# A change to a kernel

A Trainium2 kernel in Tile for eight cores. Each change is traced through the code before it is run; then its result is given, and at the end why.

## The inputs

From the reference program:

~~~python
D_MODEL = 1024
BATCH = 1
SEQ = 1024
DEPTH = 1
CHUNK = 64
Q_BLOCK = 128
PLE_DIM = 256
GDN_HEADS = 4
GDN_DK = 128
GDN_DV = 128
GDN_CONV = 4
MLA_HEADS = 4
MLA_NOPE = 128
MLA_ROPE = 64
MLA_V = 128
MLA_Q_LORA = 384
MLA_KV_LORA = 256
ROPE_THETA = 10000.0
D_FF = 2816
FFN_CONV = 3
ALPHA = (2.0 * DEPTH) ** 0.25
BETA = (8.0 * DEPTH) ** -0.25
NORM_EPS = 1e-6
GDN_QK = GDN_HEADS * GDN_DK
GDN_VW = GDN_HEADS * GDN_DV
D_IN = 2 * GDN_QK + 2 * GDN_VW + 2 * GDN_HEADS + MLA_Q_LORA + MLA_KV_LORA + MLA_ROPE
D_MIX = GDN_VW + MLA_HEADS * MLA_V
kernel_name = "hybrid_gdn_mla_convffn_deepnorm"
_drawn_inputs = setup_float32
def setup_float32(seed: int = 0) -> dict:
    key = jax.random.key(0)
    ks = jax.random.split(key, 24)
    f32 = jnp.float32
    L = DEPTH
    def nrm(k, shape, scale):
        return jax.random.normal(k, shape, f32) * scale
    dt = jnp.exp(jax.random.uniform(ks[5], (L, GDN_HEADS), f32, math.log(1e-3), math.log(1e-1)))
    return {
        "x": nrm(ks[0], (BATCH, SEQ, D_MODEL), 1.0),
        "p": nrm(ks[1], (L, BATCH, SEQ, PLE_DIM), 1.0),
        "w_in": nrm(ks[2], (L, D_MODEL, D_IN), D_MODEL ** -0.5),
        "gdn_conv_w": nrm(ks[3], (L, GDN_CONV, 2 * GDN_QK + GDN_VW), GDN_CONV ** -0.5),
        "gdn_a_log": jnp.log(jax.random.uniform(ks[4], (L, GDN_HEADS), f32, 1.0, 16.0)),
        "gdn_dt_bias": dt + jnp.log(-jnp.expm1(-dt)),
        "gdn_norm_g": 1.0 + nrm(ks[6], (L, GDN_DV), 0.02),
        "mla_q_norm_g": 1.0 + nrm(ks[7], (L, MLA_Q_LORA), 0.02),
        "mla_w_q_up": nrm(ks[8], (L, MLA_Q_LORA, MLA_HEADS * (MLA_NOPE + MLA_ROPE)), MLA_Q_LORA ** -0.5),
        "mla_kv_norm_g": 1.0 + nrm(ks[9], (L, MLA_KV_LORA), 0.02),
        "mla_w_kv_up": nrm(ks[10], (L, MLA_KV_LORA, MLA_HEADS * (MLA_NOPE + MLA_V)), MLA_KV_LORA ** -0.5),
        "w_out": nrm(ks[11], (L, D_MIX, D_MODEL), BETA * D_MIX ** -0.5),
        "ln1_g": 1.0 + nrm(ks[12], (L, D_MODEL), 0.02),
        "ln1_b": nrm(ks[13], (L, D_MODEL), 0.02),
        "ffn_w_up": nrm(ks[14], (L, D_MODEL, 2 * D_FF), D_MODEL ** -0.5),
        "ffn_conv_w": nrm(ks[15], (L, FFN_CONV, 2 * D_FF), FFN_CONV ** -0.5),
        "ffn_conv_b": nrm(ks[16], (L, 2 * D_FF), 0.01),
        "ffn_w_down": nrm(ks[17], (L, D_FF, D_MODEL), BETA * D_FF ** -0.5),
        "ple_w_gate": nrm(ks[18], (L, D_MODEL, D_MODEL), D_MODEL ** -0.5),
        "ple_b_gate": nrm(ks[19], (L, D_MODEL), 0.01),
        "ple_w_proj": nrm(ks[20], (L, PLE_DIM, D_MODEL), BETA * PLE_DIM ** -0.5),
        "ln2_g": 1.0 + nrm(ks[21], (L, D_MODEL), 0.02),
        "ln2_b": nrm(ks[22], (L, D_MODEL), 0.02),
    }
def setup_float32(seed=0):
    import zlib
    import numpy as np
    out = dict(_drawn_inputs(seed))
    spreads = {}
    factors = {'gdn_a_log': 2.87,
     'gdn_norm_g': 39.16,
     'mla_q_norm_g': 8.0,
     'mla_kv_norm_g': 8.0,
     'ln1_g': 2.844,
     'ln1_b': 2.722,
     'ffn_conv_b': 8.0,
     'ple_b_gate': 200.0,
     'ln2_g': 20.707,
     'ln2_b': 21.331}
    for name, (base, spread) in spreads.items():
        noise = np.random.default_rng([zlib.crc32(name.encode()), seed]).standard_normal(out[name].shape)
        drawn = base * np.exp(spread * noise) if base else spread * noise
        out[name] = __import__('jax').numpy.asarray(drawn.astype(out[name].dtype))
    for name, factor in factors.items():
        out[name] = (out[name] * factor).astype(out[name].dtype)
    return out
def setup_inputs():
    return {k: jnp.asarray(v).astype(jnp.bfloat16) for k, v in setup_float32(0).items()}
~~~

## The kernel

This version passes the check below. Parts that the changes do not touch are left out, as marked.

~~~python
import ml_dtypes
import numpy as np
import concourse.bass as bass
from concourse import mybir
from concourse.libnrt import PhysicalAddress, get_dma_mask_from_physical, logical_to_physical_core_id
F32 = mybir.dt.float32
BF = mybir.dt.bfloat16
ALU = mybir.AluOpType
ACT = mybir.ActivationFunctionType
AX = mybir.AxisListType
RG = [list(range(8))]
ALPHA = 2.0**0.25
EPS = 1e-6
BIG = 1e30
SC = 192.0**-0.5
DUMP = None
KB = 1024
def input_shard_spec():
    return {"p": (None, None, ("core_a", "core_b", "hbm"), None)}
def _bf(a):
    return np.ascontiguousarray(a).astype(ml_dtypes.bfloat16)
def _tables():
    i = np.arange(128)
    t, s = i[:, None], i[None, :]
    blk = lambda n: (t // n) == (s // n)
    mats = [np.eye(128)]
    mats.append((t <= s) * 1.0)
    mats.append(np.where(s >= t, 0.0, -BIG))
    mats.append((blk(8) & (s > t)) * 1.0)
    mats.append((blk(8) & (s < t)) * 1.0)
    for n in (8, 16, 32, 64):
        mats.append((blk(2 * n) & (t // n % 2 == 0) & (s // n % 2 == 1)) * -1.0)
    constb = _bf(np.concatenate(mats, 1))
    inv = 10000.0 ** (-np.arange(0, 64, 2, dtype=np.float64) / 64)
    ang = np.arange(1024)[:, None] * inv[None, :]
    cos, sin = np.cos(ang), np.sin(ang)
    ropet = np.concatenate([cos, sin], 1).astype(np.float32)
    ct = np.concatenate([cos, cos], 1).T.reshape(64, 8, 128).transpose(1, 0, 2)
    st = np.concatenate([-sin, sin], 1).T.reshape(64, 8, 128).transpose(1, 0, 2)
    ropef = np.concatenate([ct, st], 1).reshape(8 * 128, 128).astype(np.float32)
    key_chunk = np.arange(1024) // 64
    mk = np.zeros((8, 2, 1024))
    for c in range(8):
        for r in range(2):
            mk[c, r] = np.where(key_chunk <= 2 * c + r, 0.0, -BIG)
    ind = np.zeros((2, 4, 128))
    ind[0, :, :64] = 1
    ind[1, :, 64:] = 1
    sel = np.zeros((8, 128, 9))
    for c in range(8):
# ... lines 51 to 54 left out
class _Region:
    def __init__(self, pool, base, end):
        self.pool, self.at, self.end = pool, base, end
    def tile(self, shape, dtype, name, bufs=1):
        n = 4 if dtype == F32 else 2
        for d in shape[1:]:
            n *= d
        n = (n + 31) // 32 * 32
        off = self.at
        self.at += n * bufs
        assert self.at <= self.end, (name, self.at, self.end)
        return self.pool.tile(shape, dtype, name=name, offset=off, bufs=bufs), off
def kernel(tc, ins, outs):
    nc = tc.nc
    V, S, G, T = nc.vector, nc.scalar, nc.gpsimd, nc.tensor
    ins = {k: v[tuple(slice(None) for _ in v.shape)] for k, v in ins.items()}
    I = {k: v[0] for k, v in ins.items()}
# ... lines 72 to 74 left out
    def dump(name, ap):
        if DUMP is not None:
            DUMP(nc, name, ap)
    def mm(out, l, r, start, stop, **kw):
        return T.matmul(out, l, r, start=start, stop=stop, **kw)
    def bc(ap, axis, n):
        a = ap.unsqueeze(axis)
        sh = list(a.shape)
        sh[axis] = n
        return a.to_broadcast(sh)
    nosync = mybir.DependencyInfo(mybir.DependencyClass.NoSync, mybir.DependencyReason.DATA)
    def after(inst, prev):
        tc.add_manual_dep(inst.ins, prev.ins.name, nosync, reason="activation table order")
        return inst
    def last_send():
        return next(i.name for i in reversed(nc.cur_bb.bb.instructions) if type(i).__name__.startswith("InstRemoteDMABroadcast"))
    flat = lambda t: t[:].rearrange("p a b -> p (a b)")
    bulk = []
    def ld(dst, src, behind=None):
        i = nc.sync.dma_start(out=dst, in_=src)
        if behind is not None:
            tc.add_manual_dep(i.ins, behind, sync_dep, reason="leave the queue to the exchange")
        if len(bulk) >= 3:
            tc.add_manual_dep(i.ins, bulk[-3], sync_dep, reason="keep the queue short ahead of the exchanges")
        bulk.append(i.ins.name)
    with tc.sbuf_pool(name="sb", bufs=1) as pool, tc.psum_pool(name="psA", bufs=4) as psA, tc.psum_pool(
        name="psB", bufs=1
    ) as psB:
        def bankA():
            return psA.tile([128, 512], F32, name="bankA")
        def bankB():
            return psB.tile([128, 512], F32, name="bankB", bufs=4, offset=0)
        def tbankA():
            return psA.tile([128, 8, 128], BF, name="tbankA", tag="bankA")
        def tbankB():
            return psB.tile([128, 8, 128], BF, name="tbankB", tag="bankB", bufs=4, offset=0)
# ... lines 111 to 115 left out
        RA = _Region(pool, oA, oB)
        A = lambda shape, dt, name: RA.tile(shape, dt, name)[0]
        x_t = A([128, 1024], BF, "x_t")
        cb = A([128, 9, 128], BF, "cb")
        sel = A([128, 9], F32, "sel")
        colsE = A([128, 48], F32, "colsE")
# ... lines 122 to 127 left out
        eps_c = A([128, 1], F32, "eps_c")
        mhalf = A([128, 4], F32, "mhalf")
        fold = A([128, 64], BF, "fold")
        ident = cb[:, 0, :]
        Uinc = cb[:, 1, :]
        at = lambda shape, dt, name, off: pool.tile(shape, dt, name=name, offset=off)
        WUP = [128, 8, 2, 256]
# ... lines 135 to 144 left out
        def load_wup(j, off=None, behind=None):
            if off is not None:
                wup[j] = at(WUP, BF, f"wup{j}", off)
            for g in range(2):
                c0 = g * 2816 + j * 256
                ld(wup[j][:, :, g, :], I["ffn_w_up"][:, c0 : c0 + 256].rearrange("(k p) n -> p k n", p=128), behind)
        def load_wdn(j, behind=None):
            wdn[j] = at([128, 2, 1024], BF, f"wdn{j}", oE + (j + (j > 4)) * 4 * KB)
            ld(wdn[j][:], I["ffn_w_down"][j * 256 : (j + 1) * 256, :].rearrange("(k p) n -> p k n", p=128), behind)
        eG1, eG2, eM, eC = oE, oE + 31 * KB, oE + 54 * KB, oE + 86 * KB
        R1, R2, RM, RC = (
            _Region(pool, eG1, eG2),
            _Region(pool, eG2, eM),
# ... lines 158 to 160 left out
        G1 = lambda shape, dt, name, bufs=1: R1.tile(shape, dt, name, bufs)[0]
        G2 = lambda shape, dt, name, bufs=1: R2.tile(shape, dt, name, bufs)[0]
        M = lambda shape, dt, name, bufs=1: RM.tile(shape, dt, name, bufs)[0]
        C = lambda shape, dt, name, bufs=1: RC.tile(shape, dt, name, bufs)[0]
        Q4 = [128, 4, 128]
        V.memset(ones[:], 1.0)
        V.memset(eps_c[:], EPS)
        V.memset(mhalf[:], -0.5)
        i_set6a = S.preload_act_table_set("natural_log_exp_and_others")
        diag_, oDiag = RC.tile([128, 6144], BF, "diag")
# ... lines 171 to 173 left out
        halo, oHalo = RM.tile([3, 1024], BF, "halo")
        def load_win(tl, a, b, t0=0):
            ld(tl[:, :, t0 : t0 + b - a], I["w_in"][:, a:b].rearrange("(k p) n -> p k n", p=128))
# ... lines 177 to 183 left out
        KR = M([66, 1024], BF, "KR")
        nc.sync.dma_start(out=x_t[:], in_=I["x"][bass.ds(pid * 128, 128), :])
        nc.sync.dma_start(out=cb[:, 0, :], in_=constb_h[:, 0:128])
        nc.sync.dma_start(out=w_b8[:], in_=I["w_in"][:, 2048:2056].rearrange("(k p) n -> p k n", p=128))
        nc.sync.dma_start(out=rowsE[:], in_=I["gdn_conv_w"].rearrange("t (c f) -> (t c) f", f=128))
        nc.sync.dma_start(out=halo[:], in_=I["x"][bass.ds((pid * 128 + 1021) % 1024, 3), :])
        nc.sync.dma_start(out=sel[:], in_=sel_h[bass.ds(pid * 128, 128), :])
        load_win(w_k, 512, 1024)
        nc.sync.dma_start(out=cb[:, 1:9, :], in_=constb_h[:, 128:1152].rearrange("p (a b) -> p a b", b=128))
        load_win(w_v, 1024, 1536)
        load_win(w_ab, 2056, 2760)
# ... lines 195 to 198 left out
        G.dma_start(out=ad[:, 0, :], in_=ins["gdn_a_log"].to_broadcast([128, 4]))
        G.dma_start(out=ad[:, 1, :], in_=ins["gdn_dt_bias"].to_broadcast([128, 4]))
        G.dma_start(out=rowsF[0:3, :], in_=ins["mla_q_norm_g"].rearrange("o (c f) -> (o c) f", f=128))
        G.dma_start(out=rowsF[3:5, :], in_=ins["mla_kv_norm_g"].rearrange("o (c f) -> (o c) f", f=128))
        G.dma_start(out=rowsF[5:6, :], in_=ins["gdn_norm_g"])
        G.dma_start(out=rowsF[6:14, :], in_=ins["ln1_g"].rearrange("o (c f) -> (o c) f", f=128))
        G.dma_start(out=rowsF[14:22, :], in_=ins["ln1_b"].rearrange("o (c f) -> (o c) f", f=128))
# ... lines 206 to 208 left out
        w_pp, oPP = RM.tile([128, 2, 1024], BF, "w_pp")
# ... lines 210 to 216 left out
        def load_w_out(h, behind=None):
            ld(w_out[:, 4 * h : 4 * h + 4, :], I["w_out"][512 * h : 512 * h + 512, :].rearrange("(k p) n -> p k n", p=128), behind)
        def load_w_pg(h, behind=None):
            ld(w_pg[:, 4 * h : 4 * h + 4, :], I["ple_w_gate"][512 * h : 512 * h + 512, :].rearrange("(k p) n -> p k n", p=128), behind)
# ... lines 221 to 228 left out
        def warmup(n):
            warm = bankB()
            for _ in range(n):
                mm(warm[:, 0:128], ones[:], ones[:], True, True)
# ... lines 233 to 236 left out
        V.tensor_copy(xT[:, 0:4, 3:131], tb[:, 0:4, :])
        S.copy(xT[:, 4:8, 3:131], tb[:, 4:8, :])
        tc_ = tbankB()
        T.transpose(tc_[:, 0, 0:48], rowsE[:], cb[0:48, 0, 0:48])
        V.tensor_copy(colsE[:], tc_[:, 0, 0:48])
        th = tbankA()
        for k in range(8):
            T.transpose(th[:, k, 0:3], halo[:, k * 128 : (k + 1) * 128], cb[0:3, 0, 0:3])
        V.tensor_scalar(xT[:, :, 0:3], th[:, :, 0:3], sel[:, 8:9], None, ALU.mult)
        warmup(40)
        colsEb = C([128, 48], BF, "colsEb")
        V.tensor_copy(colsEb[:], colsE[:])
        def make_diag(base, eng):
            cw_ = colsEb[:].rearrange("p (j i) -> p i j", i=12)[:, base : base + 4, :]
            for d in range(4):
                eng.tensor_tensor(diag[:, base + d], bc(ident, 1, 4), bc(cw_[:, d, :], 2, 128), ALU.mult)
        make_diag(4, V)
        make_diag(8, G)
        make_diag(0, G)
        f512 = lambda name: pool.tile([128, 512], F32, name=name, tag="f512", offset=oF, bufs=3)
        oF = eG1 + 25 * KB
        def proj(base, wt, bank, grp, st):
            if grp[0] == 0:
                st["ps"] = bank()
            elif grp[0] == 3:
                st["ps"] = bank()
            ps = st["ps"]
            for d in grp:
                n = d % 3
# ... lines 266 to 269 left out
            if grp[-1] == 3:
                S.copy(pT[:, base + 3, :], ps[:, 0:131])
        def conv(base, bank, grp, st):
            if grp[0] == 0:
                st["cv"] = bank()
            cv = st["cv"]
            for d in grp:
                for j in range(4):
                    mm(cv[:, d * 128 : (d + 1) * 128], diag[:, base + d, j, :], pT[:, base + d, j : j + 128], j == 0, j == 3)
        def silu2_into(dst, src):
            t = f512("t")
            after(S.activation(t[:], src, ACT.Tanh, scale=0.5), i_set0)
            V.scalar_tensor_tensor(dst, t[:], 1.0, src, ALU.add, ALU.mult)
        kT = G1(Q4, BF, "kT")
        sk, sv, sq_ = {}, {}, {}
        ps_ab = bankB()
        for k in range(8):
            mm(ps_ab[:, 0:8], xT[:, k, 3:131], w_b8[:, k, :], k == 0, k == 7)
        ab = G1([128, 8], F32, "ab")
        V.tensor_tensor(ab[:, 0:4], ps_ab[:, 0:4], ad[:, 1, :], ALU.add)
        V.tensor_scalar(ab[:, 4:8], ps_ab[:, 4:8], -1.0, None, ALU.mult)
        nab = G1([128, 8], F32, "nab")
        V.scalar_tensor_tensor(nab[:], ab[:], -1.0, ab[:], ALU.mult, ALU.min)
        after(S.activation(nab[:], nab[:], ACT.Exp), i_set6a)
        S.activation(nab[:], nab[:], ACT.Ln, bias=1.0)
        sp = G1([128, 8], F32, "sp")
        V.scalar_tensor_tensor(sp[:], ab[:], 0.0, nab[:], ALU.max, ALU.add)
        ea = G1([128, 4], F32, "ea")
        i_ea = after(S.activation(ea[:], ad[:, 0, :], ACT.Exp), i_set6a)
        g = G1([128, 4], F32, "g")
        V.scalar_tensor_tensor(g[:], sp[:, 0:4], -1.0, ea[:], ALU.mult, ALU.mult)
        sb = G1([128, 4], F32, "sb")
        i_sb = S.activation(sb[:], sp[:, 4:8], ACT.Exp, scale=-0.5)
        ghl = G1([128, 2, 4], BF, "ghl")
        V.tensor_copy(ghl[:, 0, :], g[:])
        V.tensor_tensor(ghl[:, 1, :], g[:], ghl[:, 0, :], ALU.subtract)
        sbB = G1(Q4, BF, "sbB")
        V.tensor_copy(sbB[:], bc(sb[:], 2, 128))
        proj(4, w_k, bankA, (0, 1, 2), sk)
        proj(4, w_k, bankA, (3,), sk)
        gB = G1([128, 2, 4, 128], BF, "gB")
        ps_c = bankB()
        for n in range(2):
            mm(ps_c[:, 0:4], Uinc, ghl[:, n, :], n == 0, n == 1)
        for n in range(2):
            mm(ps_c[:, 4:8], ones[:], ghl[:, n, :], n == 0, n == 1)
        cc = G1([128, 8], F32, "cc")
        V.tensor_copy(cc[:], ps_c[:, 0:8])
        ngc = G1([128, 4], F32, "ngc")
        V.tensor_scalar(ngc[:], cc[:, 0:4], -1.0, None, ALU.mult)
        V.tensor_copy(gB[:].rearrange("p a b c -> p (a b) c"), bc(ghl[:].rearrange("p a b -> p (a b)"), 2, 128))
        ps_sb = bankB()
        for h in range(4):
# ... lines 323 to 328 left out
        for h in range(4):
            o = ps_rq[:, h * 128 : (h + 1) * 128]
            mm(o, gB[:, 0, h, :], Uinc, True, False)
            mm(o, gB[:, 1, h, :], Uinc, False, False)
            mm(o, ident, cb[:, 2, :], False, True)
        sq = G1(Q4, BF, "sq")
        V.tensor_tensor(sq[:], kT[:], kT[:], ALU.mult)
        proj(8, w_v, bankB, (0,), sv)
# ... lines 337 to 343 left out
        V.tensor_tensor(ksb[:], ps_sb[:], flat(kT), ALU.mult)
        kp = G2(Q4, BF, "kp")
        V.tensor_tensor(flat(kp), ksb[:], rk[:], ALU.mult)
        Eq = G2(Q4, BF, "Eq")
        for h in range(4):
            after(S.activation(Eq[:, h, :], ps_rq[:, h * 128 : (h + 1) * 128], ACT.Exp, bias=ngc[:, h : h + 1]), i_set6)
        ex = G2([128, 12], F32, "ex")
        kdl = G1([128, 4], F32, "kdl")
        V.tensor_tensor(kdl[:], cc[:, 4:8], cc[:, 0:4], ALU.subtract)
        after(S.activation(ex[:, 0:8], cc[:], ACT.Exp), i_set6)
        i_ex = after(S.activation(ex[:, 8:12], kdl[:], ACT.Exp), i_set6)
        i_set0 = after(S.preload_act_table_set("exp_and_others"), i_ex)
        sbh = G2([128, 4], F32, "sbh")
        V.tensor_scalar(sbh[:], sb[:], 0.5, None, ALU.mult)
        V.tensor_tensor(fold[:], ident[:, 0:64], ident[:, 64:128], ALU.add)
        proj(8, w_v, bankB, (1, 2), sv)
        tbe = tbankA()
        for h in range(4):
            T.transpose(tbe[:, h, :], Eq[:, h, :], ident)
        El8 = G1(Q4, BF, "El8")
        V.tensor_tensor(El8[:], tbe[:, 0:4, :], bc(cb[:, 4, :], 1, 4), ALU.mult)
        proj(8, w_v, bankB, (3,), sv)
        kvs = M([128, 640], BF, "kvs")
        G.memset(kvs[:, 512:640], 0.0)
        st = M([128, 8], F32, "st")
        kvf = M([128, 320], F32, "kvf")
        junk = M([128, 384], BF, "junk")
        rt = M([128, 4, 32], F32, "rt")
        kr = M([128, 64], BF, "kr")
        abq, oAbq = RM.tile([128, 384], F32, "abq")
        KV = at([128, 8, 640], BF, "KV", oD + 8192)
        pst = {}
        def f_lat(nm, a, b, c0, c1):
            if a == 0:
                pst[nm] = bankB()
            for k in range(a, b):
                mm(pst[nm][:, 0 : c1 - c0], xT[:, k, 3:131], w_ab[:, k, c0:c1], k == 0, k == 7)
        def f_kv():
            f_lat("kv", 6, 8, 384, 704)
            ps_kv = pst["kv"]
            V.tensor_copy(kvf[:, 256:320], ps_kv[:, 256:320])
            S.activation(junk[:, 0:256], ps_kv[:, 0:256], ACT.Square, accum_out=st[:, 0:1])
            G.tensor_scalar(st[:, 1:2], st[:, 0:1], 1.0 / 256, EPS, ALU.mult, ALU.add)
            G.tensor_tensor(st[:, 2:3], st[:, 1:2], mhalf[:, 0:1], ALU.pow)
            V.tensor_scalar(kvs[:, 0:256], ps_kv[:, 0:256], st[:, 2:3], None, ALU.mult)
            cos_, sin_ = ropet[:, 0:32], ropet[:, 32:64]
            G.tensor_tensor(rt[:, 0, :], kvf[:, 256:288], cos_, ALU.mult)
            G.tensor_tensor(rt[:, 1, :], kvf[:, 288:320], sin_, ALU.mult)
            G.tensor_tensor(rt[:, 2, :], kvf[:, 256:288], sin_, ALU.mult)
            G.tensor_tensor(rt[:, 3, :], kvf[:, 288:320], cos_, ALU.mult)
            G.tensor_tensor(kr[:, 0:32], rt[:, 0, :], rt[:, 1, :], ALU.subtract)
            G.tensor_tensor(kr[:, 32:64], rt[:, 2, :], rt[:, 3, :], ALU.add)
        def f_cq():
            f_lat("cq", 6, 8, 0, 384)
            ps_cq = pst["cq"]
            S.copy(abq[:], ps_cq[:, 0:384])
            rF = tbankB()
            T.transpose(rF[:, 0, 0:22], rowsF[:], cb[0:22, 0, 0:22])
            V.tensor_copy(colsF[:], rF[:, 0, 0:22])
        def f_tbl():
            tbl = tbankB()
            for l in range(2):
                T.transpose(tbl[:, l, :], kvs[:, l * 128 : (l + 1) * 128], ident)
            T.transpose(tbl[0:64, 2, :], kr[:], ident)
            V.tensor_copy(kvs[:, 256:512], tbl[:, 0:2, :].rearrange("p a b -> p (a b)"))
            V.tensor_copy(kvs[0:64, 512:640], tbl[0:64, 2, :])
            with tc.collective(replica_groups=RG, shared_outs=[KV[:]], sems=1) as c1:
                (r1,) = c1.sems
                c1.remote_dma_broadcast_einops(KV[:], kvs[:], remote_sem=r1, repeat="R p f -> S p R f")
                c1.wait_inc(r1, 16, acquire=[KV[:]])
        rhsu, oRhsu = R2.tile([128, 4, 256], BF, "rhsu")
        kdq = G2([128, 4, 256], BF, "kdq")
        vT = G2(Q4, BF, "vT")
        qT = G2(Q4, BF, "qT")
        base = G2([128, 4, 256], BF, "base")
        egr, oEgr = R2.tile(Q4, BF, "egr")
        qsq = G2(Q4, BF, "qsq")
        rq = G2([128, 4], F32, "rq")
        ptT = M([128, 2, 128], BF, "ptT")
        def f_tbk():
            tbk = tbankB()
            for h in range(4):
                T.transpose(tbk[:, h, :], kp[:, h, :], ident)
            V.tensor_tensor(rhsu[:, :, 0:128], tbk[:, 0:4, :], bc(ex[:, 0:4], 2, 128), ALU.mult)
            V.tensor_tensor(kdq[:, :, 0:128], tbk[:, 0:4, :], bc(ex[:, 8:12], 2, 128), ALU.mult)
        def f_r0():
            ps_r0 = bankA()
            for h in range(4):
                o = ps_r0[:, h * 128 : (h + 1) * 128]
                mm(o, gB[:, 0, h, :], Uinc, True, False)
                mm(o, gB[:, 1, h, :], Uinc, False, True)
            S.activation(flat(egr), ps_r0[:], ACT.Exp)
        G.tensor_tensor(base[:, :, 0:128], bc(ident, 1, 4), bc(ex[:, 4:8], 2, 128), ALU.mult)
        def f_tbv():
            tbv = tbankB()
            for h in range(4):
                T.transpose(tbv[:, h, :], vT[:, h, :], ident)
            V.tensor_tensor(rhsu[:, :, 128:256], tbv[:, 0:4, :], bc(sbh[:], 2, 128), ALU.mult)
        def f_qk():
            ps_qk = bankA()
            for h in range(4):
                mm(ps_qk[:, h * 128 : (h + 1) * 128], kp[:, h, :], qT[:, h, :], True, True)
            V.tensor_tensor(kdq[:, :, 128:256], ps_qk[:].rearrange("p (a b) -> p a b", b=128), Eq[:], ALU.mult)
        def f_qn():
            ps_qn = bankA()
            for h in range(4):
                mm(ps_qn[:, h : h + 1], qsq[:, h, :], ones[:, 0:1], True, True)
            V.tensor_scalar(rq[:], ps_qn[:, 0:4], 4.0 * EPS, 128.0, ALU.add, ALU.mult)
            G.tensor_tensor(rq[:], rq[:], mhalf[:], ALU.pow)
        cqh, oCqh = RM.tile([128, 384], BF, "cqh")
        cqT = M([128, 3, 128], BF, "cqT")
        wqs = M([128, 3, 4, 128], BF, "wqs")
        wkT = at([128, 8, 128], BF, "wkT", oHalo)
        qn = A(Q4, BF, "qn")
        rr = at(Q4, BF, "rr", oAbq)
        qa, oQA = RM.tile([128, 2, 4, 128], BF, "qa")
        mq = {}
        def f_cqT():
            S.activation(junk[:, 0:384], abq[:], ACT.Square, accum_out=st[:, 3:4])
            G.tensor_scalar(st[:, 4:5], st[:, 3:4], 1.0 / 384, EPS, ALU.mult, ALU.add)
            G.tensor_tensor(st[:, 5:6], st[:, 4:5], mhalf[:, 0:1], ALU.pow)
            V.tensor_scalar(cqh[:], abq[:], st[:, 5:6], None, ALU.mult)
            wv = w_qu[:].rearrange("p k (h f) -> p k h f", f=192)
            for k in range(3):
                G.tensor_copy(wqs[:, k, :, 0:64], wv[:, k, :, 128:192])
                G.tensor_copy(wqs[:, k, :, 64:96], wv[:, k, :, 160:192])
                G.tensor_copy(wqs[:, k, :, 96:128], wv[:, k, :, 128:160])
            tbq = tbankB()
            for k in range(3):
                T.transpose(tbq[:, k, :], cqh[:, k * 128 : (k + 1) * 128], ident)
            V.tensor_tensor(cqT[:], tbq[:, 0:3, :], bc(colsF[:, 0:3], 2, 128), ALU.mult)
        def f_wkT():
            tbw = tbankB()
            for h in range(4):
                for l in range(2):
                    T.transpose(tbw[:, h * 2 + l, :], w_kv[:, l, h * 256 : h * 256 + 128], ident)
            S.copy(wkT[:], tbw[:])
        def f_qnope():
            ps = bankB()
            for h in range(4):
                for k in range(3):
                    mm(ps[:, h * 128 : (h + 1) * 128], w_qu[:, k, h * 192 : h * 192 + 128], cqT[:, k, :], k == 0, k == 2)
            S.copy(flat(qn), ps[:])
        def f_qrope(i):
            ps = bankA()
            if i == 0:
                for h in range(4):
                    for k in range(3):
                        mm(ps[:, h * 128 : (h + 1) * 128], wqs[:, k, h, :], cqT[:, k, :], k == 0, k == 2)
                V.tensor_tensor(rr[:], ps[:].rearrange("p (a b) -> p a b", b=128), bc(ropef[:], 1, 4), ALU.mult)
            else:
                mm(ps[0:64, :], fold[:], flat(rr), True, True)
                S.copy(qr[0:64].rearrange("p a b -> p (a b)"), ps[0:64, :])
        def f_qa(l):
            ps = bankA()
            for h in range(4):
                mm(ps[:, h * 128 : (h + 1) * 128], wkT[:, h * 2 + l, :], qn[:, h, :], True, True)
            S.activation(qa[:, l].rearrange("p a b -> p (a b)"), ps[:], ACT.Copy, scale=colsF[:, 3 + l : 4 + l])
        ps_zt = {}
        def f_z(a, b):
            if a == 0:
                ps_zt["z"] = bankA()
            for k in range(a, b):
                mm(ps_zt["z"][:], xT[:, k, 3:131], w_z[:, k, :], k == 0, k == 7)
        def f_pp(n):
            if n == 0:
                tb = tbankA()
                for k in range(2):
                    T.transpose(tb[:, k, :], p_t[:, k * 128 : (k + 1) * 128], ident)
                V.tensor_copy(ptT[:], tb[:, 0:2, :])
                return
            ps = bankA()
            for k in range(2):
                mm(ps[:], ptT[:, k, :], w_pp[:, k, (n - 1) * 512 : n * 512], k == 0, k == 1)
            S.copy(pp[:, (n - 1) * 512 : n * 512], ps[:])
        def f_conv(base, g, st_, dst=None, bank=bankB):
            conv(base, bank, g, st_)
            if dst is not None:
                silu2_into(flat(dst), st_["cv"][:])
        def f_qdone():
            V.tensor_tensor(base[:, :, 128:256], qT[:], egr[:], ALU.mult)
            S.activation(flat(qsq), flat(qT), ACT.Square)
            f_qk()
        fills = [
            (960, lambda: f_lat("kv", 0, 3, 384, 704)),
            (960, lambda: f_lat("kv", 3, 6, 384, 704)),
            (640, f_kv),
            (1024, lambda: f_conv(8, (0, 1), sv)),
            (1024, lambda: f_conv(8, (2, 3), sv, vT)),
            (1152, lambda: f_lat("cq", 0, 3, 0, 384)),
            (1152, lambda: f_lat("cq", 3, 6, 0, 384)),
            (800, f_cq),
            (512, f_tbk),
            (384, f_tbl),
            (384, f_cqT),
            (512, f_tbv),
            (1024, f_wkT),
            (1536, f_qnope),
            (1536, lambda: f_qrope(0)),
            (1024, lambda: f_qa(0)),
            (512, lambda: f_qrope(1)),
            (1024, lambda: f_qa(1)),
            (1048, lambda: proj(0, w_q, bankA, (0,), sq_)),
            (1048, lambda: proj(0, w_q, bankA, (1,), sq_)),
            (1048, lambda: proj(0, w_q, bankA, (2,), sq_)),
            (1048, lambda: proj(0, w_q, bankA, (3,), sq_)),
            (1024, lambda: f_conv(0, (0, 1), sq_, None, bankA)),
            (1024, lambda: f_conv(0, (2, 3), sq_, qT, bankA)),
            (1024, f_r0),
            (1024, lambda: f_z(0, 2)),
            (1024, lambda: f_z(2, 4)),
            (1024, lambda: f_z(4, 6)),
            (1024, lambda: f_z(6, 8)),
        ]
        early = len(fills) - 18
        def piece(n=1):
            for _ in range(n):
                if fills:
                    fills.pop(0)[1]()
        owed = [0]
        def fillt(cols):
            owed[0] += cols
            while fills and owed[0] >= fills[0][0] // 2:
                c, fn = fills.pop(0)
                owed[0] -= c
                fn()
            if not fills:
                owed[0] = 0
        P2 = [128, 2, 128]
        fillt(1900)
        ps_g = [bankA(), bankA()]
        for h in range(4):
            mm(ps_g[h // 2][:, (h % 2) * 128 : (h % 2 + 1) * 128], kp[:, h, :], kp[:, h, :], True, True)
        fillt(1000)
        GT = G1(Q4, BF, "GT")
        oCT = R1.at
        CT = [G1(Q4, BF, f"CT{l}") for l in range(4)]
        oXX = R1.at
        R1.at += 2 * 2 * 1024
        oY = R1.at
        R1.at += 2 * 4 * 512
        oNN = R1.at
        R1.at += 2 * 2 * 1024 + 2 * 512
        assert R1.at <= oF, (R1.at - eG1)
        NN, W2, W4, XX = [None] * 2, [None] * 2, [None] * 2, [None] * 2
        def newXX(p):
            return pool.tile([128, 2, 2, 128], BF, name=f"XX{p}", tag=f"XX{p}", offset=oXX + p * 2048, bufs=2)
        def cp(p, dst, src):
            if p == 0:
                V.tensor_copy(dst, src)
            else:
                S.copy(dst, src)
        Y = [[at(P2, BF, f"Y{p}{l}", oY + (p * 4 + l) * 512) for l in range(4)] for p in range(2)]
        for p in range(2):
            for l in range(4):
                G.memset(Y[p][l][:], 0.0)
        f4 = lambda t: t[:].rearrange("p k h f -> p (k h f)")
        for p in range(2):
            hs_ = slice(2 * p, 2 * p + 2)
            pg3 = ps_g[p][:, 0:256].rearrange("p (a b) -> p a b", b=128)
            NN[p] = at([128, 2, 2, 128], BF, f"NN{p}", oNN + p * 1024)
            V.tensor_tensor(GT[:, hs_, :], pg3, Eq[:, hs_, :], ALU.mult)
            V.tensor_tensor(NN[p][:, 0], pg3, El8[:, hs_, :], ALU.mult)
            V.tensor_tensor(NN[p][:, 1], GT[:, hs_, :], bc(cb[:, 3, :], 1, 2), ALU.mult)
            for l in range(4):
                G.tensor_tensor(CT[l][:, hs_, :], GT[:, hs_, :], bc(cb[:, 5 + l, :], 1, 2), ALU.mult)
            XX[p] = newXX(p)
            V.tensor_tensor(
                XX[p][:].rearrange("p k h f -> p (k h) f"), bc(ident, 1, 4), NN[p][:].rearrange("p k h f -> p (k h) f"), ALU.subtract
            )
        def rg(ps, k, d):
            return ps[:, (k * 2 + d) * 128 : (k * 2 + d + 1) * 128]
        def apply(p, left, rt_):
            ps = bankA()
            mm(ps[:], ident, f4(left), True, False)
            for d in range(2):
                mm(rg(ps, 0, d), left[:, 1, d, :], rt_(d), False, False)
                mm(rg(ps, 1, d), rt_(d), left[:, 1, d, :], False, d == 1)
            nx = newXX(p)
            cp(p, f4(nx), ps[:])
            return nx
        for p in range(2):
            ps = bankA()
            for d in range(2):
                mm(rg(ps, 0, d), NN[p][:, 1, d, :], NN[p][:, 0, d, :], True, True)
                mm(rg(ps, 1, d), NN[p][:, 0, d, :], NN[p][:, 1, d, :], True, True)
            W2[p] = at([128, 2, 2, 128], BF, f"W2{p}", oNN + 2048 + p * 1024)
            cp(p, f4(W2[p]), ps[:])
            fillt(900)
        for p in range(2):
# ... lines 634 to 636 left out
            W4[p] = at(P2, BF, f"W4{p}", oNN + 4096 + p * 512)
            cp(p, flat(W4[p]), ps[:, 0:256])
            XX[p] = apply(p, XX[p], lambda d: W2[p][:, 0, d, :])
        fillt(900)
        for p in range(2):
            XX[p] = apply(p, XX[p], lambda d: W4[p][:, d, :])
        fillt(900)
        def blocks(ap, n, odd):
            v = ap.rearrange("p h (m e n) -> p h m e n", e=2, n=n)
            return v[:, :, :, odd, :]
        def blk1(ap, n, odd):
            return ap.rearrange("p (m e n) -> p m e n", e=2, n=n)[:, :, odd, :]
        for l in range(4):
            n = 8 << l
            pair = lambda t: t.rearrange("p (h m n) -> p h m n", h=2, n=n)
            for p in range(2):
                ps = bankA()
                for d in range(2):
                    mm(ps[:, d * 64 : (d + 1) * 64], CT[l][:, 2 * p + d, :], blk1(XX[p][:, 0, d, :], n, 0), True, True)
                cp(p, blocks(Y[p][l][:], n, 0), pair(ps[:, 0:128]))
            fillt(600)
            for p in range(2):
                ps = bankA()
                for kind in ((0, 1) if l < 3 else (1,)):
                    X = XX[p][:, kind]
                    o = ps[:, kind * 128 : kind * 128 + 128]
                    if p:
                        mm(o, ident, blocks(X, n, kind), True, False)
                    for d in range(2):
                        if kind == 0:
                            a, b = XX[p][:, 1, d, :], blk1(Y[p][l][:, d, :], n, 0)
                        else:
                            a, b = Y[p][l][:, d, :], blk1(XX[p][:, 1, d, :], n, 1)
                        mm(o[:, d * 64 : (d + 1) * 64], a, b, p == 0, p == 0 or d == 1)
                for kind in ((0, 1) if l < 3 else (1,)):
                    X = blocks(XX[p][:, kind], n, kind)
                    o = pair(ps[:, kind * 128 : kind * 128 + 128])
                    if p == 0:
                        V.tensor_tensor(X, o, X, ALU.add)
                    else:
                        S.copy(X, o)
            fillt(900)
        while any(fn is f_tbv for _, fn in fills):
            fills.pop(0)[1]()
        wn = G2(Q4, BF, "wn")
        uu = G2(Q4, BF, "uu")
        gz = G2(Q4, BF, "gz")
        for p in range(2):
            ps = bankA()
            for d in range(2):
                mm(ps[:, d * 256 : (d + 1) * 256], XX[p][:, 1, d, :], rhsu[:, 2 * p + d, :], True, True)
            pv = ps[:].rearrange("p (a b) -> p a b", b=256)
            V.tensor_scalar(wn[:, p * 2 : p * 2 + 2, :], pv[:, :, 0:128], -1.0, None, ALU.mult)
            S.copy(uu[:, p * 2 : p * 2 + 2, :], pv[:, :, 128:256])
        fillt(900)
        snd = at([128, 8, 192], BF, "snd", oD)
        CTt = G2(Q4, BF, "CTt")
        psa = bankA()
        for h in range(4):
# ... lines 696 to 703 left out
        V.tensor_copy(sv_[:, :, 0, 0:128], pa3)
        S.copy(sv_[:, :, 1, 0:128], pa3)
        V.tensor_copy(snd[:, :, 128:192], psb[:].rearrange("p (a b) -> p a b", b=64))
        AB, oAB = R2.tile([128, 8, 192], BF, "AB")
# ... lines 708 to 714 left out
        load_w_pg(1, t2)
        while len(fills) > early:
            piece()
        mid = tc.manual_schedule(engines={mybir.EngineType.DVE, mybir.EngineType.Activation})
# ... lines 719 to 721 left out
        PT = at([128, 4, 8, 128], BF, "PT", oXX)
# ... lines 723 to 725 left out
        def scan(n):
            ps = bankA()
            mm(ps[:, 0:64], AB[:, n, 0:128], Sall[:, n, :], True, True)
            return lambda: V.tensor_tensor(Sall[:, n + 1, :], ps[:, 0:64], AB[:, n, 128:192], ALU.add)
        def scores(h):
            sc = xsc[h] = psB.tile([128, 1024], F32, name=f"sc{h % 2}", offset=(h % 2) * 4096)
            for n in range(2):
                o = sc[:, n * 512 : (n + 1) * 512]
                for l in range(2):
                    mm(o, qa[:, l, h, :], KV[:, n * 4 : n * 4 + 4, 256 + l * 128 : 384 + l * 128], l == 0, False)
                mm(o, qr[:, h, :], KR[:, n * 512 : (n + 1) * 512], False, True)
        def smax(h):
            V.reduce_max(mx[:, h, 0:1], xsc[h][:], AX.X)
            V.tensor_scalar(mx[:, h, 1:2], mx[:, h, 0:1], -SC, None, ALU.mult)
        def sexp(h):
            S.activation(Ps[h], xsc[h][:], ACT.Exp, bias=mx[:, h, 1:2], scale=SC, accum_out=mx[:, h, 2:3])
        def snorm(h):
            V.reciprocal(mx[:, h, 3:4], mx[:, h, 2:3])
            V.tensor_scalar(Ps[h], Ps[h], mx[:, h, 3:4], None, ALU.mult)
        def trans(h):
            tb = xtr[h] = tbankA()
            for r in range(8):
                T.transpose(tb[:, r, :], Ps[h][:, r * 128 : (r + 1) * 128], ident)
        def tcopy(h, eng):
            eng(PT[:, h], xtr[h][:])
        def olat(h):
            ps = xol[h] = bankA()
            for l in range(2):
                for r in range(8):
                    mm(ps[:, l * 128 : (l + 1) * 128], KV[:, r, l * 128 : (l + 1) * 128], PT[:, h, r, :], r == 0, r == 7)
        def oscale(h):
            V.tensor_tensor(
                ol[:, h], xol[h][:, 0:256].rearrange("p (a b) -> p a b", b=128), bc(colsF[:, 3:5], 2, 128), ALU.mult
            )
        def wvup(h):
            ps = bankA()
            for l in range(2):
                mm(ps[:, 0:128], w_kv[:, l, h * 256 + 128 : h * 256 + 256], ol[:, h, l, :], l == 0, l == 1)
            S.copy(catT[:, 4 + h, :], ps[:, 0:128])
        V.tensor_copy(KR[0:64, :].rearrange("p (r f) -> p r f", f=128), KV[0:64, :, 512:640])
        G.memset(Sall[:, 0, :], 0.0)
# ... lines 767 to 774 left out
        for n in range(1, 7):
            add = scan(n)
            if n == 1:
                sexp(1)
# ... lines 779 to 782 left out
            else:
                piece()
            add()
            if n == 2:
                snorm(1)
            if n == 3:
                tcopy(0, S.copy)
        with tc.collective(replica_groups=RG, shared_outs=[Sin[:]], sems=1) as c3:
            (r3,) = c3.sems
# ... lines 792 to 810 left out
        oscale(1)
        while fills:
            piece()
        trans(2)
        V.tensor_tensor(base[:, :, 128:256], qT[:], egr[:], ALU.mult)
        snorm(3)
        tcopy(2, V.tensor_copy)
        S.activation(flat(qsq), flat(qT), ACT.Square)
        silu2_into(flat(gz), ps_zt["z"][:])
        f_qk()
# ... lines 821 to 823 left out
        for h in range(4):
            o = psc[:, h * 128 : (h + 1) * 128]
            mm(o, ident, base[:, h, 128:256], True, False)
            mm(o, wn[:, h, :], kdq[:, h, 128:256], False, True)
        S.copy(flat(CTt), psc[:])
        wvup(0)
        olat(2)
# ... lines 831 to 849 left out
        osq = f512("osq")
        S.activation(osq[:], ps_o[:], ACT.Square)
        oscale(2)
        wvup(1)
        olat(3)
        so = G2([128, 4, 4], F32, "so")
        V.tensor_tensor(so[:, 1, :], rq[:], rq[:], ALU.mult)
        V.tensor_reduce(so[:, 0, :], osq[:].rearrange("p (a b) -> p a b", b=128), AX.X, ALU.add)
        V.tensor_tensor(so[:, 0, :], so[:, 0, :], so[:, 1, :], ALU.mult)
        V.tensor_scalar(so[:, 1, :], so[:, 0, :], 1.0 / 128, EPS, ALU.mult, ALU.add)
        G.tensor_tensor(so[:, 2, :], so[:, 1, :], mhalf[:], ALU.pow)
        wvup(2)
        oscale(3)
        V.scalar_tensor_tensor(so[:, 3, :], so[:, 2, :], 0.5, rq[:], ALU.mult, ALU.mult)
        og = G2(Q4, BF, "og")
        for h in range(4):
            V.scalar_tensor_tensor(
# ... lines 867 to 874 left out
        def mix(ks):
            for n in range(2):
                for k in ks:
                    mm(pm[n][:], catT[:, k, :], w_out[:, k, n * 512 : (n + 1) * 512], k == 4, k == 3, skip_group_check=True)
        mix(range(4, 8))
        tb = tbankB()
        for n in range(2):
            T.transpose(tb[:, n, 0:88], rowsL[:, n, :], cb[0:88, 0, 0:88])
        mid.__exit__(None, None, None)
        lnbc = at([128, 2, 1024], BF, "lnbc", oE + 20 * KB)
# ... lines 885 to 888 left out
        RL = _Region(pool, oE + 48 * KB, eC)
        L = lambda shape, dt, name, bufs=1: RL.tile(shape, dt, name, bufs)[0]
        y1, oY1 = RL.tile([128, 1024], F32, "y1")
# ... lines 892 to 894 left out
        for n in range(2):
            sl = slice(n * 512, (n + 1) * 512)
            V.scalar_tensor_tensor(y1[:, sl], x_t[:, sl], ALPHA, pm[n][:], ALU.mult, ALU.add)
            V.bn_stats(bs[:, n, :], y1[:, sl])
        f_pp(0)
# ... lines 900 to 905 left out
        V.bn_aggr(mv[:, 0:2], bs[:].rearrange("p a b -> p (a b)"))
        G.tensor_tensor(mv[:, 2:3], mv[:, 1:2], eps_c[:], ALU.add)
        G.tensor_tensor(mv[:, 3:4], mv[:, 2:3], mhalf[:, 0:1], ALU.pow)
        xh = L([128, 1024], BF, "xh")
        for n in range(2):
# ... lines 911 to 916 left out
        for k in (0, 4, 1, 5, 2, 6, 3, 7):
            src = tbs[k // 4][:, k % 4, :]
            if k < 4:
                V.tensor_scalar(hW[:, k, 2:130], src, colsF[:, 6 + k : 7 + k], colsF[:, 14 + k : 15 + k], ALU.mult, ALU.add)
            else:
                i_ln1 = S.activation(hW[:, k, 2:130], src, ACT.Identity, scale=colsF[:, 6 + k : 7 + k], bias=colsF[:, 14 + k : 15 + k])
# ... lines 923 to 931 left out
        hm = L([128, 8, 16], F32, "hm")
        i_hm = V.tensor_tensor(hm[:], hr[:], bc(sel[:, 0:8], 2, 16), ALU.mult)
        load_wdn(3, i_hm.ins.name)
        load_wdn(4)
# ... lines 936 to 943 left out
        hx = L([128, 16], F32, "hx")
        V.tensor_reduce(hx[:], hm[:].rearrange("p r f -> p f r"), AX.X, ALU.add)
        i_halo = V.tensor_copy(hW[:, :, 0:2], hx[:].rearrange("p (a b) -> p a b", b=2))
        hh = L([128, 1024], F32, "hh")
# ... lines 948 to 950 left out
        tc.add_manual_dep(i_hh.ins, t4, nosync, reason="the halo goes first")
        G.tensor_tensor(hh[:], hh[:], lnbc[:, 1, :], ALU.add)
        for n in range(2):
            sl = slice(n * 512, (n + 1) * 512)
# ... lines 955 to 969 left out
        RL.at = oSg + 768
        def cw(tap, tl):
            i = tap * 44 + tl
            return colsL[:, i : i + 1]
        def cbias(tl):
            return colsL[:, 132 + tl : 133 + tl]
        order = list(range(22))
        seen = [0]
        def down(i, a, b):
            n, o = a // 512, a % 512
            mm(
                pd[n][:, o : o + b - a], aT[:, i, :], wdn[i // 2][:, i % 2, a:b], i == 0, i == 21, skip_group_check=True
            )
        for q_, i in enumerate(order):
            ps = bankA()
            us = [pool.tile([128, 128], F32, name=f"u{g_}", bufs=3, offset=oU + g_ * 1536) for g_ in range(2)]
            ubs = [pool.tile([128, 128], BF, name=f"ub{g_}", bufs=3, offset=oUb + g_ * 768) for g_ in range(2)]
# ... lines 987 to 995 left out
            for g_ in range(2):
                tl = g_ * 22 + i
                o = ps[:, g_ * 130 : (g_ + 1) * 130]
                S.activation(us[g_][:], o[:, 2:130], ACT.Identity, scale=cw(2, tl), bias=cbias(tl))
                V.scalar_tensor_tensor(us[g_][:], o[:, 1:129], cw(1, tl), us[g_][:], ALU.mult, ALU.add)
                i_ub = V.scalar_tensor_tensor(ubs[g_][:], o[:, 0:128], cw(0, tl), us[g_][:], ALU.mult, ALU.add)
            sg = pool.tile([128, 128], BF, name="sg", bufs=3, offset=oSg)
            after(S.activation(sg[:], ubs[0][:], ACT.Silu), i_set18b)
# ... lines 1004 to 1008 left out
            if q_ in (5, 8):
                n = (q_ - 5) // 3
                sl = slice(n * 512, (n + 1) * 512)
                after(G.tensor_scalar(th_[:, sl], th_[:, sl], 0.5, 0.5, ALU.mult, ALU.add), i_at)
                G.tensor_tensor(th_[:, sl], th_[:, sl], pp[:, sl], ALU.mult)
            if q_ in (12, 14):
                n = (q_ - 12) // 2
                sl = slice(n * 512, (n + 1) * 512)
                after(V.scalar_tensor_tensor(base2[:, sl], hh[:, sl], ALPHA, th_[:, sl], ALU.mult, ALU.add), i_ub)
        for i in range(4, 12):
            down(i, 512, 1024)
# ... lines 1020 to 1029 left out
        bs2 = L([128, 4, 6], F32, "bs2")
        V.tensor_tensor(y2[:, 0:512], pd[0][:], base2[:, 0:512], ALU.add)
        for n in range(4):
            sl = slice(n * 256, (n + 1) * 256)
            if n > 1:
                V.tensor_tensor(y2[:, sl], pd[1][:, (n - 2) * 256 : (n - 1) * 256], base2[:, sl], ALU.add)
            V.bn_stats(bs2[:, n, :], y2[:, sl])
        V.bn_aggr(mv[:, 0:2], bs2[:].rearrange("p a b -> p (a b)"))
        G.tensor_tensor(mv[:, 2:3], mv[:, 1:2], eps_c[:], ALU.add)
        G.tensor_tensor(mv[:, 3:4], mv[:, 2:3], mhalf[:, 0:1], ALU.pow)
        orow = outs[0][0].rearrange("(r p) n -> p r n", p=128)
# ... lines 1041 to 1066 left out
~~~

## The check

Each version is built for the chip and then run in the instruction-level simulator with its race detector on. The run must end, and the outputs must be finite and agree with the reference within bounds. A version can fail by a data race, a semaphore race, a deadlock, NaN or inf, wrong values, a read of memory that it has not written, or a refusal by the build. The simulator fills memory that was never written with NaN and refuses most reads of bytes that still belong to an earlier tile. Tile gives a tile its slot at its first write; tiles of one tag take their slots in the order in which the code first writes them, while other ready work may be reordered; a deadlock over slots is found when the kernel is built.

## Change 1, to the kernel above

~~~diff
--- before.py
+++ after.py
@@ -29,7 +29,7 @@
     mats.append((blk(8) & (s > t)) * 1.0)
     mats.append((blk(8) & (s < t)) * 1.0)
     for n in (8, 16, 32, 64):
-        mats.append((blk(2 * n) & (t // n % 2 == 0) & (s // n % 2 == 1)) * -1.0)
+        mats.append((blk(2 * n) & (t // n % 2 == 1) & (s // n % 2 == 0)) * -1.0)
     constb = _bf(np.concatenate(mats, 1))
     inv = 10000.0 ** (-np.arange(0, 64, 2, dtype=np.float64) / 64)
     ang = np.arange(1024)[:, None] * inv[None, :]
@@ -370,7 +370,6 @@
         junk = M([128, 384], BF, "junk")
         rt = M([128, 4, 32], F32, "rt")
         kr = M([128, 64], BF, "kr")
-        abq, oAbq = RM.tile([128, 384], F32, "abq")
         KV = at([128, 8, 640], BF, "KV", oD + 8192)
         pst = {}
         def f_lat(nm, a, b, c0, c1):
@@ -396,10 +395,13 @@
         def f_cq():
             f_lat("cq", 6, 8, 0, 384)
             ps_cq = pst["cq"]
-            S.copy(abq[:], ps_cq[:, 0:384])
+            S.activation(junk[:, 0:384], ps_cq[:, 0:384], ACT.Square, accum_out=st[:, 3:4])
+            G.tensor_scalar(st[:, 4:5], st[:, 3:4], 1.0 / 384, EPS, ALU.mult, ALU.add)
+            G.tensor_tensor(st[:, 5:6], st[:, 4:5], mhalf[:, 0:1], ALU.pow)
             rF = tbankB()
             T.transpose(rF[:, 0, 0:22], rowsF[:], cb[0:22, 0, 0:22])
             V.tensor_copy(colsF[:], rF[:, 0, 0:22])
+            V.tensor_scalar(cqh[:], ps_cq[:, 0:384], st[:, 5:6], None, ALU.mult)
         def f_tbl():
             tbl = tbankB()
             for l in range(2):
@@ -455,19 +457,16 @@
         wqs = M([128, 3, 4, 128], BF, "wqs")
         wkT = at([128, 8, 128], BF, "wkT", oHalo)
         qn = A(Q4, BF, "qn")
-        rr = at(Q4, BF, "rr", oAbq)
+        rr = M(Q4, BF, "rr")
         qa, oQA = RM.tile([128, 2, 4, 128], BF, "qa")
         mq = {}
-        def f_cqT():
-            S.activation(junk[:, 0:384], abq[:], ACT.Square, accum_out=st[:, 3:4])
-            G.tensor_scalar(st[:, 4:5], st[:, 3:4], 1.0 / 384, EPS, ALU.mult, ALU.add)
-            G.tensor_tensor(st[:, 5:6], st[:, 4:5], mhalf[:, 0:1], ALU.pow)
-            V.tensor_scalar(cqh[:], abq[:], st[:, 5:6], None, ALU.mult)
+        def f_wqs():
             wv = w_qu[:].rearrange("p k (h f) -> p k h f", f=192)
             for k in range(3):
                 G.tensor_copy(wqs[:, k, :, 0:64], wv[:, k, :, 128:192])
                 G.tensor_copy(wqs[:, k, :, 64:96], wv[:, k, :, 160:192])
                 G.tensor_copy(wqs[:, k, :, 96:128], wv[:, k, :, 128:160])
+        def f_cqT():
             tbq = tbankB()
             for k in range(3):
                 T.transpose(tbq[:, k, :], cqh[:, k * 128 : (k + 1) * 128], ident)
@@ -528,14 +527,15 @@
             (960, lambda: f_lat("kv", 0, 3, 384, 704)),
             (960, lambda: f_lat("kv", 3, 6, 384, 704)),
             (640, f_kv),
+            (0, f_wqs),
             (1024, lambda: f_conv(8, (0, 1), sv)),
             (1024, lambda: f_conv(8, (2, 3), sv, vT)),
             (1152, lambda: f_lat("cq", 0, 3, 0, 384)),
             (1152, lambda: f_lat("cq", 3, 6, 0, 384)),
             (800, f_cq),
             (512, f_tbk),
+            (384, f_cqT),
             (384, f_tbl),
-            (384, f_cqT),
             (512, f_tbv),
             (1024, f_wkT),
             (1536, f_qnope),
@@ -577,7 +577,7 @@
         fillt(1000)
         GT = G1(Q4, BF, "GT")
         oCT = R1.at
-        CT = [G1(Q4, BF, f"CT{l}") for l in range(4)]
+        R1.at += 4096
         oXX = R1.at
         R1.at += 2 * 2 * 1024
         oY = R1.at
@@ -605,8 +605,6 @@
             V.tensor_tensor(GT[:, hs_, :], pg3, Eq[:, hs_, :], ALU.mult)
             V.tensor_tensor(NN[p][:, 0], pg3, El8[:, hs_, :], ALU.mult)
             V.tensor_tensor(NN[p][:, 1], GT[:, hs_, :], bc(cb[:, 3, :], 1, 2), ALU.mult)
-            for l in range(4):
-                G.tensor_tensor(CT[l][:, hs_, :], GT[:, hs_, :], bc(cb[:, 5 + l, :], 1, 2), ALU.mult)
             XX[p] = newXX(p)
             V.tensor_tensor(
                 XX[p][:].rearrange("p k h f -> p (k h) f"), bc(ident, 1, 4), NN[p][:].rearrange("p k h f -> p (k h) f"), ALU.subtract
@@ -652,8 +650,13 @@
             for p in range(2):
                 ps = bankA()
                 for d in range(2):
-                    mm(ps[:, d * 64 : (d + 1) * 64], CT[l][:, 2 * p + d, :], blk1(XX[p][:, 0, d, :], n, 0), True, True)
-                cp(p, blocks(Y[p][l][:], n, 0), pair(ps[:, 0:128]))
+                    mm(ps[:, d * 64 : (d + 1) * 64], GT[:, 2 * p + d, :], blk1(XX[p][:, 0, d, :], n, 0), True, True)
+                V.tensor_tensor(
+                    blocks(Y[p][l][:], n, 0),
+                    ps[:, 0:128].rearrange("p (h m n) -> p h m n", h=2, n=n),
+                    bc(blk1(cb[:, 5 + l, :], n, 0), 1, 2),
+                    ALU.mult,
+                )
             fillt(600)
             for p in range(2):
                 ps = bankA()
~~~

### Trace

1. Hunks in order.
- `_tables`: the four masks at `cb[:, 5..8, :]` swap from (t even, s odd) to (t odd, s even).
- `abq` (1536 bytes of RM) is dropped.
- `f_cq`: Square, rstd and the `cqh` scaling now read `ps_cq` (tag bankB) directly, through `junk` and `st[:, 3:6]`.
- `rr` becomes its own RM tile of 1024 bytes.
- `f_cqT` is split, and its GpSimd copies become `f_wqs`.
- `fills` gains `(0, f_wqs)`, and `f_cqT` now precedes `f_tbl`.
- The `CT` tiles become a bare `R1.at += 4096`, and their products go.
- In the level loop, `GT` replaces `CT[l]` as stationary operand and the mask is applied to the PSUM result on VectorE.

2. Mask algebra. Formerly out[m,j] = sum over k of CT[k,m]·X0[k,j], with k in an even n-block, m in the odd block of the same 2n pair, and the sign -1. Now out[m,j] = sum over all k of GT[k,m]·X0[k,j], then times mask[m,j].
Does a k outside the block of j contribute? `XX` starts as `ident - NN`, and both NN planes carry blk(8) masks. The `apply` products of block-diagonal matrices stay block-diagonal, with exact zeros. At each level the update adds X0·Y, with rows odd and columns even inside one 2n block, so X0 is block-diagonal at 2n on entering the next level.
For even j, then, only k in that even block counts. The mask keeps m in the paired odd block: blk(2n), t odd, s even, times -1. Row m is the output partition, so t is m. The products agree at l=0, at l=1 and at l=3 (n=64, one pair).
`GT` is finite: `Eq` is zeroed for s<t by the -BIG row, so masked entries become zero, not NaN.

3. Operand legality of the new `V.tensor_tensor`. The output is `blocks(Y, n, 0)`, shape [128, 2, 64/n, n]. The PSUM view has the same shape. The mask view is [128, 64/n, n], broadcast at axis 1 to [128, 2, 64/n, n].
Only one tensor input lies in PSUM, which the Trainium skill's PSUM page requires of a VectorE instruction. The output is bf16 in SBUF. The existing `V.tensor_tensor(X, o, X, ALU.add)` has the same free rank. The odd column blocks of Y stay zero from `G.memset(Y[p][l][:], 0.0)`. This place closes.

4. R1 space. Four Q4 bf16 tiles are 4·1024 = 4096 bytes, exactly the new bump, so `oXX`, `oY` and `oNN` do not move. `oCT` is still defined.

5. RM space. It loses 1536 bytes and gains 1024, so it shrinks by 512 overall. `rr` follows `wqs` and precedes `qa`. Every printed use of `oAbq` is removed. Any uses of `oCqh` and `oQA` lie in left-out lines and are not judged.

6. `f_cq` runs. `cqh` is bound before the first `fillt`, so the closure finds it. The accumulator output `st[:, 3:4]` is written by ScalarE, `st[:, 5:6]` by GpSimd, and VectorE reads it afterwards; Tile places those semaphores. ScalarE and VectorE both read the bank of `ps_cq`, but the second depends on the first through `st`.
Can the longer life of `ps_cq` jam the four bankB slots? `rF` is the next allocation and takes another slot. VectorE first copies `rF`, then reads `ps_cq`. `rF` waits at most for a tile four earlier, whose readers were traced before. No cycle.
`junk` is [128, 384], which fits `junk[:, 0:384]`, and `colsF` is written in `f_cq` before `f_cqT` reads it.

7. `f_wqs`. It needs `w_qu`, whose tile and load are in left-out lines. `fillt(1900)` pops two entries (owed 1900, 940, -20). `fillt(1000)` gives 980, pops `f_kv` (340 left), then `f_wqs` at cost 0. The nine copies write all of `wqs`: columns 0:64, 64:96 and 96:128 for k = 0, 1, 2. They come well before `f_qrope(0)`.

8. The list length. `early = len(fills) - 18` is not in the diff. Before, the list held 29 entries: 18 up to and including `f_qa(1)`, then four `proj`, two `f_conv`, `f_r0` and four `f_z`, which is 11. So `early` was 11, and `while len(fills) > early` stopped just after `f_qa(1)`.
Now the list holds 30 entries and `early` is 12. Eighteen executed entries now include `f_wqs`, so the eighteenth is `f_qrope(1)`. Question: do the `fillt` calls already go past that point?

9. Count of `fillt`, as printed: 1900 + 1000 + 2·900 + 900 + 900 + 4·(600+900) + 900 = 13400. Costs accumulate as follows:
- 2560 through `f_kv` (`f_wqs` adds 0)
- 4608 after the v conv
- 6912 after the two cq pieces
- 7712 after `f_cq`
- 8224 after `f_tbk`
- 8608 and 8992 after `f_cqT` and `f_tbl`
- 9504 after `f_tbv`
- 10528 after `f_wkT`
- 12064 after `f_qnope`

At the end, 13400 - 12064 = 1336, at least 768, so `f_qrope(0)` goes (13600, owed -200). `f_qa(0)` does not. The loop on `f_tbv` finds it already gone.
Executed: 16 entries, leaving 14. `while len(fills) > early: piece()` pops `f_qa(0)` and `f_qrope(1)`, leaves 12 and stops. `f_qa(1)` stays at the head of the list when `mid` starts.

10. Who reads what `f_qa(1)` writes? `scores(h)` has `mm(o, qa[:, l, h, :], KV[...], l == 0, False)` for l in 0, 1, so it reads `qa[:, 1]`. The only printed writer of `qa[:, 1]` is `f_qa(1)`.
`scores(1)` must be traced before `sexp(1)`, at n == 1 of the loop, and that trip's printed branch calls no `piece()`. The printed `piece()` calls are in the later `else` and in `while fills`, both after that. The lines between the `Sall` memset and the loop, which must hold the `scores` calls, are left out; a `piece()` ahead of `scores(0)` there would save it, but no printed line shows one. The old count ended exactly at `f_qa(1)`, which fits `scores` needing everything up to it.

11. What follows. Tile orders a read after writers already traced. A later write becomes a write after that read, so no wait brings `f_qa(1)` ahead. `qa` has its slot from `f_qa(0)`, so the tile exists and half of it is unwritten. RM is a bump region, and no printed earlier tile sits on those bytes, so they hold the NaN fill. The l = 1 matmuls add NaN to `sc`, and `reduce_max`, the exponent and the sums carry it on.

12. Weighing. The mask swap, the removal of `CT`, the `f_cq` rewrite and the RM layout close. The slot count that `early` encodes is off by one: `f_qa(1)` is left behind, and scores would be formed from an unwritten half of `qa`. Unless an unprinted `piece()` precedes `scores(0)`, this happens on every schedule. The forecast is NaN on the way to the output; the same event could instead be reported as a read of unwritten memory.

Verdict before the run: it produces NaN or inf (chance of passing: 25 in 100).

### Result

The version read memory that it had not written, or went out of bounds.

~~~text
concourse.bass_interp.WorkerFailure: Worker process crashed during simulation: 1 (exit code 1), 2 (exit code 1), 3 (exit code 1), 4 (exit code 1), 5 (exit code 1), 6 (exit code 1), 7 (exit code 1), 8 (exit code 1)
Worker 1 raised RuntimeError: Attempt to read data for sbuf tensor qa_494 (id: 90) accessed memory that's uninitialized
(The other workers' errors are in this exception's `raised`, and on stderr.)
~~~

## Trying a fix

Steps 8 to 10 found it. The tensor `qa_494` in Worker 1's message is `qa`, whose `qa[:, 1]` half no executed entry wrote. `fills` grew to 30, but `- 18` stayed, leaving `f_qa(1)` at the head. The repair must count 19 entries, leaving 11 as before.

~~~diff
--- before.py
+++ after.py
@@ -556,5 +556,5 @@
             (1024, lambda: f_z(6, 8)),
         ]
-        early = len(fills) - 18
+        early = len(fills) - 19
         def piece(n=1):
             for _ in range(n):
~~~

The list has 19 entries through `f_qa(1)`, so `early` becomes 11 and the drain writes both halves of `qa` before `mid` starts. The tail again holds the original 11 entries, so its later `piece()` calls meet the same work. No tile or byte is added. The remaining risk is a left-out placement at `oCqh`, `oQA` or `oCT` that the shifted RM layout or the longer use of `GT` disturbs, or rounding, and it is small. Chance of passing: 88 in 100.

The patched version passed the check.

The pass confirms that the cut was the fault and that the change holds with it mended; the patched version was not run on a chip. The patch cures the fault: `f_qa(1)` is again traced before `mid`, and the same 11 entries stay behind as in the earlier kernel. It gives up no part of the change. No other printed line cuts `fills` by a count. The mask swap, the `f_cq` rewrite and the RM layout were passed together, none tested alone.

## Why change 1 failed

The deciding rule is that Tile orders a read after the writers already traced, so a write traced later is not brought ahead of it. In the kernel before the change, 29 - 18 gave 11, which put the cut just behind `f_qa(1)` and protected `scores`. A run on a chip would be wrong too (not run): the code forms scores from bytes the kernel has not yet written there.

The trace in hindsight. The cause was reached, though the first-named symptom was not the reported one: the run refused the read, an alternative step 12 allowed. Steps 8 to 10 decided it, and their counts agree on a recount. Step 11 is false in "The l = 1 matmuls add NaN to `sc`": the run stopped at the uninitialised read of `qa`. Step 10 is false in "The printed `piece()` calls are in the later `else` and in `while fills`": one more stands in `while len(fills) > early`, which step 9 had counted. Step 10 rested on left-out `scores` calls; the result settles that no unseen call saved `f_qa(1)`. That the mask swap and the `f_cq` rewrite hold is supported by the patched version's pass, in the simulator.

To carry over. When an entry is added to a work list that is cut by a position counted from its length, recompute which entry the cut falls on, and check that every entry writing a tile read after the cut still runs before that read.
